# A change to a kernel

A Trainium2 kernel in raw Bass for eight cores. Each change is traced through the code before it is run; then its result is given, and at the end why.

## The inputs

From the reference program:

~~~python
D_MODEL = 1024
BATCH = 4
SEQ = 8192
DEPTH = 1
DEC_BATCH = 16
DEC_SEQ = 64
PAST_LEN = 1024
CHUNK = 64
POOL_WINDOWS = (2, 4, 8, 16)
N_POOL_GROUPS = len(POOL_WINDOWS)
POOL_WIDTH = D_MODEL // 2
POOL_GROUP_DIM = POOL_WIDTH // N_POOL_GROUPS
POOL_HIST = max(POOL_WINDOWS) - 1
GMLP_CHUNK = 128
N_GMLP_HEADS = 4
GMLP_WIDTH = D_MODEL - POOL_WIDTH
GMLP_HEAD_DIM = GMLP_WIDTH // N_GMLP_HEADS
MIX_WIDTH = POOL_WIDTH + GMLP_WIDTH
IN_WIDTH = POOL_WIDTH + 2 * GMLP_WIDTH
D_FF = 4 * D_MODEL
EPS = 1e-6
kernel_name = "hymba_pool_gmlp_stream_step"
def setup_inputs(seed: int = 0) -> dict:
    key = jax.random.key(seed)
    ks = jax.random.split(key, 16)
    f32 = jnp.float32
    nrm = lambda k, s, sc: jax.random.normal(k, s, f32) * sc
    return {
        "x_prompt": nrm(ks[0], (BATCH, SEQ, D_MODEL), 1.0),
        "x_sample": nrm(ks[1], (DEC_BATCH, DEC_SEQ, D_MODEL), 1.0),
        "state_pool": nrm(ks[2], (DEPTH, DEC_BATCH, POOL_HIST, POOL_WIDTH), 1.0),
        "norm1_g": 1.0 + nrm(ks[3], (DEPTH, D_MODEL), 0.02),
        "w_in": nrm(ks[4], (DEPTH, D_MODEL, IN_WIDTH), D_MODEL ** -0.5),
        "pool_w": nrm(ks[5], (DEPTH, N_POOL_GROUPS, POOL_GROUP_DIM, POOL_GROUP_DIM), POOL_GROUP_DIM ** -0.5),
        "pool_scale": 1.0 + nrm(ks[6], (DEPTH, POOL_WIDTH), 0.1),
        "gmlp_ws": nrm(ks[7], (DEPTH, N_GMLP_HEADS, GMLP_CHUNK, GMLP_CHUNK), GMLP_CHUNK ** -0.5),
        "gmlp_b": 1.0 + nrm(ks[8], (DEPTH, N_GMLP_HEADS, GMLP_CHUNK), 0.1),
        "w_out": nrm(ks[9], (DEPTH, MIX_WIDTH, D_MODEL), MIX_WIDTH ** -0.5),
        "norm2_g": 1.0 + nrm(ks[10], (DEPTH, D_MODEL), 0.02),
        "w_up": nrm(ks[11], (DEPTH, D_MODEL, D_FF), D_MODEL ** -0.5),
        "w_down": nrm(ks[12], (DEPTH, D_FF, D_MODEL), D_FF ** -0.5),
        "normf_g": 1.0 + nrm(ks[13], (D_MODEL,), 0.02),
    }
~~~

## The kernel

This version passes the check below. Parts that the changes do not touch are left out, as marked.

~~~python
import contextlib
import numpy as np
import concourse.bass as bass
import concourse.mybir as mybir
from concourse.bass_utils import run_bass_kernel_spmd
F32 = mybir.dt.float32
BF16 = mybir.dt.bfloat16
I32 = mybir.dt.int32
AF = mybir.ActivationFunctionType
ALU = mybir.AluOpType
NCORES = 8
D = 1024
NT = 3
TOK = NT * 128
TB = [0, 3, 6, 10, 14, 18, 22, 26, 30, 33]
UB = [0, 3] + list(range(6, 33, 2)) + [33]
NS, NU, NB = len(TB) - 1, len(UB) - 1, TB[-1]
LAST, LASTU, LASTB = NS - 1, NU - 1, NB - 1
AW = 16 + TOK
NRING = 5
NXB = 10
NHB = 3
NSTG = 2
EPS = 1e-6
RSQRT_MAGIC = 0x5f3759df
PORD = (3, 6, 2, 1, 5, 7, 4)
USES = {1: ((0, 0, 1), (1, 1, 1)), 2: ((1, 0, 1), (1, 1, -1)), 3: ((0, 1, 1), (1, 1, 1)), 4: ((0, 0, 1), (1, 0, 1)),
        5: ((0, 0, 1), (0, 1, -1)), 6: ((1, 1, 1),), 7: ((0, 0, 1),)}
COMBOS = ((3, (1, 0), (1, 1), 1), (6, (0, 0), (1, 0), 1), (1, (0, 0), (1, 1), -1), (7, (0, 1), (1, 1), 1), (4, (0, 1), (0, 0), 1))
UPO = (0, 2, 4, 6, 1, 3, 5, 7)
POOL_W = (2, 4, 8, 16)
C_INV, C_PSC, C_HIST, NCONST = 0, 64, 68, 196
def unit_of(t):
    return max(u for u in range(NU) if UB[u] <= t)
def tile_of(t):
    return max(j for j in range(NS) if TB[j] <= t)
def units_of(j):
    return [u for u in range(NU) if tile_of(UB[u]) == j]
def wide(u):
    return (UB[u + 1] - UB[u]) * 128
def chunks(u):
    return (4, 2) if wide(u) == 256 else (2, 4)
def squared(t):
    return tile_of(t) < 2 or tile_of(t) == LAST
class Sig:
    def __init__(self, name, step=1):
        self.name, self.step, self.n, self.sem, self.at = name, step, 0, None, {}
    def hit(self, *key):
        self.n += self.step
        self.at[key] = self.n
        return self.sem, self.step
class Eng:
    def __init__(self, e):
        self.e, self.seen = e, {}
    def wait_ge(self, sig, *key):
        if self.e is None:
            return
        v = sig.at[key]
        if self.seen.get(sig.name, 0) < v:
            self.e.wait_ge(sig.sem, v)
            self.seen[sig.name] = v
class Count:
    def op(self, *a, **k):
        return self
    matmul = transpose = activation = tensor_tensor = tensor_scalar = op
    scalar_tensor_tensor = tensor_copy = reciprocal = memset = op
    dma_start = then_inc = op
def opening():
    s = [("fill", 8, None), ("g1b", 0), ("g1b", 1),
         ("sq1", 0), ("fill", 6, ("x", 0)), ("fill", 2, ("sq", 0)), ("va1", 0), ("sr1", 0), ("rc1", 0), ("ap1", 0),
         ("fill", 3, ("rs", 0)),
         ("sq1", 2), ("va1", 2), ("trp1", 0), ("sq1", 1), ("va1", 1), ("sr1", 2), ("rc1", 2), ("ap1", 2), ("sqh",),
         ("sr1", 1), ("rc1", 1), ("ap1", 1), ("fill", 6, ("sq", 2)), ("vh", 0, 0, 0), ("fill", 5, ("rs", 2)),
         ("trp1", 2), ("sq1", 4), ("fill", 2, ("rs", 1)), ("trp1", 1), ("chh",), ("cc1", 4), ("ap1", 4), ("aph",),
         ("sq1", 3), ("vh", 0, 2, 0), ("vh", 0, 1, 0), ("wi", 0, 2), ("trp1", 4), ("wi", 0, 3), ("halot",),
         ("vh", 1, 1, 0), ("halom",), ("cc1", 3), ("ap1", 3), ("wi", 0, 0), ("trp1", 3), ("pl", 0, 0), ("wi", 0, 1),
         ("sq1", 5), ("cc1", 5), ("ap1", 5),
         ("vh", 1, 1, 1), ("vh", 1, 0, 0), ("vh", 0, 0, 1), ("vh", 1, 0, 1), ("vh", 0, 1, 1), ("vh", 0, 2, 1),
         ("pl", 0, 1), ("wi", 0, 4), ("trp1", 5), ("wi", 0, 5), ("pl", 0, 2), ("wi", 0, 6), ("vh", 1, 2, 0), ("pl", 0, 3), ("ah", 0),
         ("pw",), ("vh", 1, 2, 1), ("wi", 0, 7), ("wi", 1, 4), ("wi", 1, 5), ("wi", 1, 0), ("gm", 0, 0), ("mx", 0, 0), ("wi", 1, 1),
         ("gm", 0, 1), ("mx", 0, 1), ("wi", 1, 2), ("gm", 0, 2), ("mx", 0, 2), ("wi", 1, 3), ("gm", 0, 3), ("mx", 0, 3)]
    s += [("fold", 0, g) for g in range(4)] + [("pl", 1, 0)] + [("fold", 1, g) for g in range(4)]
    s += [("rl", 4), ("pl", 1, 1), ("wo", 0, 0, 0), ("wo", 0, 0, 1), ("ap2", 0), ("sq2", 0), ("wo", 0, 1, 0),
          ("wo", 0, 1, 1), ("va2", 0), ("ap2", 1), ("sq2", 1), ("wo", 0, 2, 0), ("va2", 1), ("trp2", 0),
          ("wo", 0, 2, 1), ("ap2", 2), ("sq2", 2), ("pl", 1, 2), ("wi", 1, 6), ("trp2", 1), ("wi", 1, 7), ("pl", 1, 3), ("ah", 1),
          ("va2", 2), ("trp2", 2), ("gm", 1, 0), ("mx", 1, 0),
          ("pup", 0, 0, 0, 0), ("gm", 1, 1), ("mx", 1, 1), ("pup", 0, 0, 0, 1), ("gm", 1, 2), ("mx", 1, 2),
          ("pup", 0, 0, 0, 2), ("gm", 1, 3), ("mx", 1, 3), ("pup", 0, 0, 0, 3), ("pup", 0, 0, 1, 0), ("pup", 0, 0, 1, 1), ("wo", 1, 0, 0),
          ("wo", 1, 0, 1), ("ap2", 3), ("sq2", 3), ("wo", 1, 1, 0),
          ("va2", 3), ("wo", 1, 1, 1), ("ap2", 4), ("sq2", 4), ("trp2", 3), ("wo", 1, 2, 0), ("va2", 4), ("wo", 1, 2, 1), ("ap2", 5),
          ("sq2", 5), ("trp2", 4), ("va2", 5), ("pup", 0, 0, 1, 2), ("trp2", 5),
          ("pup", 0, 0, 1, 3)]
    s += [("st", q) for q in range(4)]
    return s
def weave(steps, into):
    return [x for k, st in enumerate(steps) for x in [st] + into.get(k, [])]
def front(u):
    nb, t0 = UB[u + 1] - UB[u], UB[u]
    f = [[("v", u, n)] for n in range(nb)] + ([[("vc",)]] if u == LASTU else [])
    f += [[("wi", u, 0), ("wi", u, 1)], [("wi", u, 2), ("pl", u, 0), ("wi", u, 3)], [("pl", u, 1), ("wi", u, 4), ("wi", u, 5)],
          [("wi", u, 6), ("wi", u, 7), ("pl", u, 2)], [("pl", u, 3), ("ah", u)] + ([("so",)] if u == LASTU else []),
          [("gm", u, k) for k in range(4)] + [("mx", u, 0)], [("mx", u, 1), ("mx", u, 2)], [("mx", u, 3)]]
    w = []
    for n in range(nb):
        w += [[("wo", u, n, 0), ("wo", u, n, 1)] + ([("ap2", t0 + n)] if squared(t0) else []) + [("sq2", t0 + n)]]
    return f, w
def norm2(u):
    ts = range(UB[u], UB[u + 1])
    return [("va2", t) for t in ts] if squared(UB[u]) else [("ch2", u)] + [("ap2", t) for t in ts]
def xconv(u, c0, c1):
    return [[("xt", u, c), ("xc", u, c)] for c in range(c0, c1)]
def put(into, at, *lists):
    for k, x in enumerate(lists):
        into.setdefault(at + k, []).extend(x)
def pair_mid():
    s = []
    for c in range(4):
        for h in range(2):
            q = 4 * c + h
            s += [("pup", i, c, h, m) for i in range(2) for m in range(4) if (i, c) != (0, 0)] + [("rl", q + 5), ("st", q + 4)]
        for hh in range(2):
            q = 4 * c + 2 + hh
# ... lines 123 to 125 left out
    for i in range(2):
        for hh in range(2):
            s += [("pdn", i, 3, hh, n) for n in range(NT)]
            if i == 1:
                s += [("rl", 19 + hh)]
    at = {st: k for k, st in enumerate(s)}
    into = {}
    for c in range(4):
        downs = [st for st in s if st[0] == "pdn" and st[2] == c]
        for i in range(5):
            put(into, at[downs[2 * i + (3 if c == 0 else 1)]], [("bc", c, i), ("bs", c, i)])
    a = at[("pup", 1, 0, 0, 0)]
    put(into, a, [("xt", 2, 0), ("xt", 2, 1)])
    a = at[("pdn", 0, 0, 0, 0)]
    put(into, a, [("sq1", 6)], [("sq1", 7)], [("xc", 2, 0), ("xt", 2, 2)], [("xc", 2, 1), ("xt", 2, 3)], [("ch1", 2), ("sq1", 8)], [("dg", 2), ("sq1", 9)])
    a = at[("pdn", 0, 0, 1, 0)]
    put(into, a, [], [("ch1", 3)], [("xc", 2, 2), ("xt", 3, 0)], [], [("xc", 2, 3), ("xt", 3, 1)])
    put(into, at[("pup", 0, 1, 0, 1)], [], [], [], [("dg", 3)])
    spots = [k for k, st in enumerate(s) if st[0] in ("pup", "pdn")]
    k0 = spots.index(at[("pup", 0, 1, 0, 1)])
    for u in (2, 3):
        f, w = front(u)
        for part in f:
            put(into, spots[k0], part)
            k0 += 1
        put(into, spots[k0 - len(f) + 1], [("rb", u)])
        for c, k in enumerate((0, 1, 9, 10)):
            put(into, spots[k0 + k], [("xc", u + 1, c)] + ([("xt", u + 1, c + 2)] if c < 2 else []))
        if u == 3:
            put(into, spots[k0 - len(f)], [("xt", 4, 0), ("xt", 4, 1)])
        k0 += 4
        for part in w:
            put(into, spots[k0], part)
            k0 += 1
        put(into, spots[k0], [("ch2", u)])
        put(into, spots[k0 + 1], [("ap2", UB[u])])
        if u == 2:
            put(into, spots[k0 + 2], [("ap2", 7)])
        k0 += 8
    put(into, at[("pdn", 0, 3, 0, 0)], [("trp2", 6), ("ap2", 9)], [("trp2", 7)], [("trp2", 8)])
    put(into, at[("pdn", 0, 3, 1, 0)], [("trp2", 9)])
    put(into, at[("pdn", 0, 3, 1, 2)], [("sqf", 0), ("sqf", 1), ("sqf", 2), ("chf", 0)])
    put(into, at[("pdn", 1, 3, 0, 0)], [("apf", 0), ("ys", 0)], [("apf", 1), ("ys", 1)], [("apf", 2), ("ys", 2)],
        [("xl", 10), ("xl", 11), ("xl", 12)])
    return weave(s, into)
def period(j):
# ... lines 172 to 182 left out
    if j < LAST:
        tn = [t for t in range(TB[j + 1] + 2, TB[j + 2]) if t > 12]
        un = units_of(j + 1)
        put(into, 8, [("xl", t) for t in tn])
        for u, at in ((un[0], 17 if j == 2 else 8), (un[1], 26)):
            ts = range(UB[u], UB[u + 1])
            put(into, at, *[[("sq1", t)] for t in ts])
            put(into, at + 2, [("ch1", u)], [("dg", u)])
        put(into, 22 if j == 2 else 15, [("rb", un[0])])
        for c in range(4 if j > 2 else 0):
# ... lines 193 to 238 left out
NLOADS = 16 + 22 * 6 + 16
def build_nc():
    nc = bass.Bass("TRN2", target_bir_lowering=False, dynamic_dma_scratch_size=8192)
    def din(name, shape, dt=F32):
        return nc.dram_tensor(name, list(shape), dt, kind="ExternalInput").ap()
    def dout(name, shape, dt=F32):
        return nc.dram_tensor(name, list(shape), dt, kind="ExternalOutput").ap()
# ... lines 246 to 266 left out
    scr = nc.dram_tensor("scr", [16, 128, 8, 512], BF16, kind="Internal").ap()
    cmb = nc.dram_tensor("cmb", [8, 2, 128, 8, 512], BF16, kind="Internal").ap()
    TL = opening() + pair_mid()
# ... lines 270 to 272 left out
    for st in TL:
        if st[0] in ("ap1", "ap2", "aph"):
            hb_of[st] = len(hb_seq) % NHB
            hb_seq.append(st)
    with contextlib.ExitStack() as es:
        def sb(name, shape, dt):
            return es.enter_context(nc.sbuf_tensor(name, list(shape), dt))
        X = sb("X", [128, NXB, D], F32)
        XH = X[0:16, 6, :]
        HB = [sb(f"HB{j}", [128, D], BF16) for j in range(NHB)]
        HT = sb("HT", [128, 8, 256], BF16)
        H2T0 = sb("H2T0", [128, 8, 512], BF16)
        A = sb("A", [128, 4, AW], F32)
        PQ = [sb(f"PQ{j}", [128, AW], F32) for j in range(2)]
        DT = sb("DT", [128, 4, 256], BF16)
        UT = sb("UT", [128, 4, 256], BF16)
        V = sb("V", [128, 2, 512], BF16)
        S = sb("S", [128, 5, 16, 256], BF16)
        SFLAT = S[:].rearrange("p a k t -> p (a k t)")
        ST = SFLAT[:, 0:32 * TOK].rearrange("p (m t) -> p m t", t=TOK)
        S4 = S[:, 0:4, :, :].rearrange("p (f h) k t -> p f h k t", f=2)
        QUAD = {"A11": S[:, 0, :, :], "A21": S[:, 1, :, :], "A12": S[:, 2, :, :], "A22": S[:, 3, :, :], "E1": S[:, 4, :, :]}
        CB = [SFLAT[:, 12288 + 2048 * b:14336 + 2048 * b].rearrange("p (k c) -> p k c", c=512) for b in range(2)]
        G1B = SFLAT[:, 12288:14336].bitcast(F32)
        H2T = [H2T0[:, :, 0:TOK], SFLAT[:, 16384:16384 + 8 * TOK].rearrange("p (k t) -> p k t", t=TOK)]
        STG = [sb(f"STG{b}", [128, 512], F32) for b in range(NSTG)]
        VF = STG[0][:]
        HT0 = ST[:, 8:16, :]
        HTH = SFLAT[:, 0:128].rearrange("p (k t) -> p k t", t=16)
        DT0 = SFLAT[:, 14336:14336 + 4 * TOK].rearrange("p (k t) -> p k t", t=TOK)
        PWT = SFLAT[:, 15872:16384].rearrange("p (g c) -> p g c", g=4)
        ONE = SFLAT[0:1, 2304:2560].bitcast(F32)
        WIN = sb("WIN", [128, 3, 4096], BF16)
        WINC = WIN[:, 0:2, :].rearrange("p q (h k c) -> p q h k c", h=2, k=8)
        WINV = WIN[:, 2, :].rearrange("p (h k c) -> p h k c", h=2, k=8)
        WOUT = sb("WOUT", [128, 2, 8, 512], BF16)
        RING = [sb(f"RING{s}", [128, 8, 512], BF16) for s in range(NRING)]
# ... lines 310 to 313 left out
        GFB = sb("GFB", [128, D], F32)
        WARM = sb("WARM", [1, 1], F32)
        JUNK = sb("JUNK", [128, D], BF16)
        ONES = sb("ONES", [128, 128], F32)
        IDB = sb("IDB", [128, 128], BF16)
        PWF = S[:, 4, 12:16, :].rearrange("p k t -> p (k t)").bitcast(F32).rearrange("p (g c) -> p g c", g=4)
        CST = sb("CST", [128, NCONST], F32)
        PSC = CST[:, C_PSC:C_PSC + 4]
        INVC = CST[:, C_INV:C_INV + 64]
        HSA = CST[:, C_HIST:C_HIST + 128].rearrange("p (g s t) -> p g s t", s=2, t=16)
        WSMT = sb("WSMT", [128, 4, 128], BF16)
        WSMTS = sb("WSMTS", [128, 4, 128], BF16)
        BB = sb("BB", [128, 4, 128], F32)
        GT = PQ[0]
        KINDS = ("1", "2", "f", "h")
        SS = {k: sb("SS" + k, [128, 14], F32) for k in KINDS}
        RS = {k: sb("RS" + k, [128, 14], F32) for k in KINDS}
        VAR = {k: sb("VAR" + k, [128, 14], F32) for k in KINDS}
        NWT, NW2 = sb("NWT", [128, 14], F32), sb("NW2", [128, 14], F32)
        ps = es.enter_context(nc.psum_tensor("ps", [128, 8, 512], F32))
        ROW = ST[0:1, 0:6, :].rearrange("p a b -> p (a b)").bitcast(F32)
        WRAW = RING[4]
        sigs = {}
        def sig(name, step=1):
            sigs[name] = Sig(name, step)
            return sigs[name]
        P_FILL, P_G1, P_TR, P_WI, P_V, P_GM, P_WO = (sig("p_" + n) for n in ("fill", "g1", "tr", "wi", "v", "gm", "wo"))
        P_FOLD, P_HALO, P_UP, P_DN, P_DM = (sig("p_" + n) for n in ("fold", "halo", "up", "dn", "dm"))
        A_SQ, A_RT, A_HT, A_A, A_U, A_V, A_RE = (sig("a_" + n) for n in ("sq", "rt", "ht", "a", "u", "v", "re"))
        A_FOLD, A_HALO, A_Y, A_XC = (sig("a_" + n) for n in ("fold", "halo", "y", "xc"))
        D_SET, D_G1, D_BC, D_AC, D_PA, D_A, D_UF, D_RS, D_VA, D_HB, D_DT, D_AH = (sig("d_" + n) for n in ("set", "g1", "bc", "ac", "pa", "a", "uf", "rs", "va", "hb", "dt", "ah"))
        D_GT, D_MX, D_WO, D_ST, D_DN, D_Y, D_PW, D_C = (sig("d_" + n) for n in ("gt", "mx", "wo", "st", "dn", "y", "pw", "c"))
        XL = [sig(f"xl{b}", 16) for b in range(NXB)]
        XS = [sig(f"xs{b}", 16) for b in range(2)]
        YS = [sig(f"ys{b}", 16) for b in range(NXB)]
        YT = [sig(f"yt{b}", 16) for b in range(2 * NT)]
        RL = [sig(f"rl{s}", 16) for s in range(NRING)]
        RC = [sig(f"rc{s}", 16) for s in range(NRING)]
        SCS = [sig(f"scs{s}", 16) for s in range(NRING)]
        LD = {k: sig("ld_" + k, 16) for k in ("row", "g1c", "id", "xh", "w00", "w01", "w10", "w11", "w20", "w21", "cst", "pw", "wsa", "wsb",
                                              "bb", "wr0", "wr1", "wo0", "wo1", "g2", "wsc", "wsd", "gf")}
        XT = [sig(f"xt{b}", 16) for b in range(NSTG)]
        CBS = [sig(f"cbs{b}", 16) for b in range(2)]
        P_RB, A_RB, D_DG = sig("p_rb"), sig("a_rb"), sig("d_dg")
        OUT = [sig(f"out{k}", 16) for k in range(4)]
        def xb(t):
            return X[:, t % NXB, :]
        def xl(t):
            return XS[t] if t < 2 else XL[t % NXB]
        def rl(seq):
            return (RC if seq < 16 else RL)[seq % NRING]
        def hbuf(kind, *a):
            return HB[hb_of[(kind,) + a]]
        def ht(u):
            return (HT0, H2T[1])[u] if u < 2 else HT[:, :, 0:wide(u)]
        def h2t(j):
            return H2T[j] if j < 2 else H2T0[:, :, 0:(TB[j + 1] - TB[j]) * 128]
        def part(name, u):
            if u > 1:
                return {"DT": DT, "UT": UT, "MIXT": UT, "V": V}[name]
            if (name, u) == ("DT", 0):
                return DT0
            o = {"DT": (None, 16), "UT": (24, 20), "MIXT": (24, 20), "V": (4, 28)}[name][u]
            t = ST[:, o:o + 4, :]
            return t.rearrange("p a b -> p (a b)").rearrange("p (n c) -> p n c", c=512) if name == "V" else t
        def segs(u):
            if u == LASTU:
                return [(16, 0, 64), (96, 64, 64)]
            return [(16, 0, wide(u))]
        def prev(u):
            return 0 if u == 2 else u - 1
        def xrow(u):
            w = wide(u)
            return R1[u % 2][:, 0:w].rearrange("q (n t) -> q n t", t=128)
        def quads(j, m):
            if j == LAST:
                return ST[:, m, :]
            q, m4 = UPO[m // 4], m % 4
            return S4[:, q % 2, :, (q // 2) * 4 + m4, :]
        def shaped(j, o):
            return o[:, 0:TOK] if j == LAST else o.rearrange("p (h t) -> p h t", h=2)
        LHS = {3: "A11", 6: "E1", 2: "A21", 1: "E1", 5: "A11", 7: "A12", 4: "A22"}
        NEED = {3: None, 6: "E1", 2: "A21", 1: "E1b", 5: "A11", 7: "A12", 4: None}
        def sources(seq):
            gi, q = divmod(seq - 16, 22)
            if gi < 6 and q < 8:
                return [(slice(0, 8), scr[UPO[q]], ("s", UPO[q]))]
            if gi < 6:
                p, h = PORD[(q - 8) // 2], (q - 8) % 2
                if p in (2, 5):
                    o, kk = (8, 0) if p == 2 else (12, 4)
                    return [(slice(4 * r, 4 * r + 4), scr[o + 2 * h + r][:, kk:kk + 4, :], ("s", o + 2 * h + r)) for r in range(2)]
                return [(slice(0, 8), cmb[p, h], ("c", p, 2 * h + 1))]
            q = seq - 148
            return [(slice(0, 8), scr[q], ("s", q))]
        def src_of(seq):
            c, r = divmod(seq, 4)
            return (w_up[2 * c + r], 2 * c + r) if r < 2 else (w_down[r - 2, c], 8 + (r - 2) * 4 + c)
        stored = {src_of(q)[1]: q for q in range(16)}
        combo_at = {p: i for i, (p, _, _, _) in enumerate(COMBOS)}
        def slot_users(seq):
            if seq < 16:
                c, r = divmod(seq, 4)
                if r < 2:
                    return [(P_UP, ("p", 1, c, r, 3)), (SCS[seq % NRING], (src_of(seq)[1],))]
                return [(P_DN, ("p", 1, c, r - 2, NT - 1)), (SCS[seq % NRING], (src_of(seq)[1],)), (D_BC, (c, 4))]
            gi, q = divmod(seq - 16, 22)
            if gi < 6:
                return [(P_UP, (gi + 2, 4 * q + 3))] if q < 8 else [(P_DM, (gi + 2, PORD[(q - 8) // 2], (q - 8) % 2))]
            q = seq - 148
            return [(P_UP, (LAST, 4 * q + 3))] if q < 8 else [(P_DN, (LAST, (q - 8) // 4, (q - 8) % 4, NT - 1))]
        bank_of = {}
        def mlp_done(t):
            j = tile_of(t)
            return (D_DN, ("p", j, 3, 1, t - TB[j])) if j < 2 else (D_PA, (j, PORD[-1]))
        def pe_program(e, x):
            free = [(b, None) for b in range(8)]
            def take(key, evac):
                b, last = free.pop(0)
                if last is not None:
                    e.wait_ge(last[0], *last[1])
                bank_of[key] = b
                open_[key] = (b, evac)
                return ps[:, b, :]
            def bank(key):
                return ps[:, bank_of[key], :]
            def close(key):
                free.append(open_.pop(key))
            open_ = {}
            def win_ready(p, h):
                e.wait_ge(LD[f"w{p}{h}"], 0)
            def ht_ready(u, n):
                if u < 2:
                    e.wait_ge(A_HT, 1, UB[u] + n)
                else:
                    e.wait_ge(A_XC, u, chunks(u)[0] - 1)
            def h2_ready(j):
                for t in range(TB[j], TB[j + 1]):
                    e.wait_ge(A_HT, 2, t)
            fills = 0
            for st in TL:
                k = st[0]
                if k == "fill":
                    e.wait_ge(D_SET, "zero")
                    if st[2] is not None:
# ... lines 459 to 461 left out
                        elif what == "sq":
                            e.wait_ge(A_SQ, "1", t)
                        else:
                            e.wait_ge(D_RS, "1", t)
                    for _ in range(st[1]):
                        o = take(("fill", fills), (P_FILL, (fills,)))
# ... lines 468 to 488 left out
                elif k == "halot":
                    e.wait_ge(D_HB, "aph")
                    o = take(st, (A_HT, (0, 0))).bitcast(BF16)
                    for c in range(8):
# ... lines 493 to 658 left out
        def tail_pieces(n):
            return [(0, 512)] if n < NT - 1 else [(0, 256), (256, 512)]
        def act_program(e, x):
            def bank(key):
                return ps[:, bank_of[key], :]
            junk = [0]
            def square(kind, t, src, width, *key):
                p = src.shape[0]
                if junk[0]:
                    e.wait_ge(A_SQ, "j", junk[0])
                x.activation(out=JUNK[0:p, 0:width], in_=src, func=AF.Square,
                             accum_out=SS[kind][0:p, t:t + 1]).then_inc(*A_SQ.hit(*key))
                junk[0] += 1
                A_SQ.at[("j", junk[0])] = A_SQ.n
            e.wait_ge(D_SET, "one")
            x.dma_start(out=PWF[:, 0, :], in_=ident[:, :]).then_inc(*LD["id"].hit(0))
            x.activation(out=WARM[:], in_=ONE[0:1, 0:1], func=AF.Sqrt).then_inc(*A_RT.hit("warm"))
            for st in TL:
                k = st[0]
                if k == "sq1":
                    t = st[1]
                    e.wait_ge(xl(t), t)
                    if t >= NXB:
                        e.wait_ge(D_RS, "1", t - NXB)
                    square("1", t % NXB, xb(t), D, "1", t)
                elif k == "sq2":
# ... lines 685 to 687 left out
                    if t >= NXB:
                        e.wait_ge(D_RS, "2", t - NXB)
                    square("2", t % NXB, xb(t), D, "2", t)
                elif k == "sqf":
                    t = st[1]
                    sg, key = mlp_done(t)
                    e.wait_ge(sg, *key)
                    if t >= NXB:
                        e.wait_ge(D_RS, "f", t - NXB)
                    square("f", t % NXB, xb(t), D, "f", t)
                elif k == "sqh":
                    e.wait_ge(LD["xh"], 0)
                    e.wait_ge(D_SET, "ssh")
                    square("h", 0, XH, D, "h", 0)
                elif k == "sr1":
                    kind, t = "1", st[1]
                    e.wait_ge(D_VA, kind, t)
                    x.activation(out=RS[kind][:, t % NXB:t % NXB + 1], in_=VAR[kind][:, t % NXB:t % NXB + 1],
                                 func=AF.Sqrt).then_inc(*A_RT.hit(kind, t))
                elif k in ("trp1", "trp2"):
                    t, kind = st[1], int(k[3])
                    j = tile_of(t)
                    n = t - TB[j]
                    e.wait_ge(P_TR, kind, t)
                    if kind == 1:
                        dst = ht(j)
                        if j == 1:
                            e.wait_ge(P_FILL, nfill - 1)
# ... lines 716 to 726 left out
                    x.activation(out=dst[:, :, n * 128:n * 128 + 128],
                                 in_=bank(st).bitcast(BF16)[:, 0:1024].rearrange("p (k t) -> p k t", t=128),
                                 func=AF.Copy).then_inc(*A_HT.hit(kind, t))
                elif k == "halot":
                    e.wait_ge(P_TR, 0, 0)
                    x.activation(out=HTH[:], in_=bank(st).bitcast(BF16)[:, 0:128].rearrange("p (k t) -> p k t", t=16),
                                 func=AF.Copy).then_inc(*A_HT.hit(0, 0))
                elif k == "halom":
                    e.wait_ge(P_HALO, 0)
                    x.activation(out=A[:, :, 0:16], in_=bank(st)[:, 0:64].rearrange("p (m t) -> p m t", t=16),
# ... lines 737 to 769 left out
                elif k == "v" or (k == "vh" and st[3] == 1):
# ... lines 771 to 777 left out
                    else:
                        e.wait_ge(P_GM, prev(u), 3)
                        e.wait_ge(D_RS, "1", t)
                        dst = V[:, n, :]
                        if t == LASTB:
                            e.wait_ge(A_XC, LASTU, chunks(LASTU)[0] - 1)
                            dst = VF
                        x.activation(out=dst, in_=src, func=AF.Gelu_apprx_tanh, scale=RS["1"][:, t % NXB:t % NXB + 1]).then_inc(*A_V.hit(u, n))
                elif k == "fold":
                    hh, q = st[1], st[2]
# ... lines 788 to 810 left out
                elif k == "tl":
# ... lines 812 to 820 left out
                    e.wait_ge(D_VA, "t", n)
                    x.activation(out=RS[kd][:, 10:11], in_=VAR[kd][:, 10:11], func=AF.Sqrt).then_inc(*A_RT.hit("t", n))
                    e.wait_ge(D_RS, "t", n)
                    x.activation(out=xb(t)[:, 0:512], in_=xb(t)[:, 0:512], func=AF.Copy,
                                 scale=RS[kd][:, 10:11]).then_inc(*A_Y.hit(n))
                    e.wait_ge(A_Y, n)
                    x.dma_start(out=yall[t * 128:(t + 1) * 128, 0:512], in_=xb(t)[:, 0:512]).then_inc(*YT[n].hit(0))
        def dve_program(e, x):
            def bank(key):
                return ps[:, bank_of[key], :]
            def newton(kind, c0, c1, names):
                VR, Y = VAR[kind][:, c0:c1], RS[kind][:, c0:c1]
                N1, N2 = NWT[:, c0:c1], NW2[:, c0:c1]
                x.tensor_scalar(out=VR, in0=SS[kind][:, c0:c1], scalar1=1.0 / D, scalar2=EPS, op0=ALU.mult,
                                op1=ALU.add).then_inc(*D_C.hit("now"))
                e.wait_ge(D_C, "now")
                x.tensor_scalar(out=Y.bitcast(I32), in0=VR.bitcast(I32), scalar1=-0.5, scalar2=float(RSQRT_MAGIC), op0=ALU.mult,
                                op1=ALU.add).then_inc(*D_C.hit("now"))
                for r in range(3):
                    e.wait_ge(D_C, "now")
                    x.tensor_tensor(out=N1, in0=Y, in1=Y, op=ALU.mult).then_inc(*D_C.hit("now"))
                    e.wait_ge(D_C, "now")
                    x.scalar_tensor_tensor(out=N2, in0=N1, scalar=-0.5, in1=VR, op0=ALU.mult, op1=ALU.mult).then_inc(*D_C.hit("now"))
                    e.wait_ge(D_C, "now")
                    ins = x.scalar_tensor_tensor(out=Y, in0=N2, scalar=1.5, in1=Y, op0=ALU.add, op1=ALU.mult)
                    if r < 2:
                        ins.then_inc(*D_C.hit("now"))
                ins.then_inc(*D_RS.hit(*names[0]))
                for nm in names[1:]:
                    D_RS.at[nm] = D_RS.n
            def newton_col(kind, t):
                c = t % NXB
                VH, Y, N2 = VAR[kind][:, c:c + 1], RS[kind][:, c:c + 1], NWT[:, c:c + 1]
                x.tensor_scalar(out=VH, in0=SS[kind][:, c:c + 1], scalar1=-0.5 / D, scalar2=-0.5 * EPS, op0=ALU.mult,
                                op1=ALU.add).then_inc(*D_C.hit("now"))
                e.wait_ge(D_C, "now")
                x.tensor_scalar(out=Y.bitcast(I32), in0=VH.bitcast(I32), scalar1=-0.5,
                                scalar2=float(RSQRT_MAGIC - (1 << 30) - (1 << 22)), op0=ALU.mult,
                                op1=ALU.add).then_inc(*D_C.hit("now"))
                for r in range(3):
                    e.wait_ge(D_C, "now")
                    x.scalar_tensor_tensor(out=N2, in0=Y, scalar=VH, in1=Y, op0=ALU.mult, op1=ALU.mult).then_inc(*D_C.hit("now"))
                    e.wait_ge(D_C, "now")
                    ins = x.scalar_tensor_tensor(out=Y, in0=N2, scalar=1.5, in1=Y, op0=ALU.add, op1=ALU.mult)
                    if r < 2:
                        ins.then_inc(*D_C.hit("now"))
                ins.then_inc(*D_RS.hit(kind, t))
            def hb_free(st):
                at = hb_seq.index(st)
                if at >= NHB:
                    old = hb_seq[at - NHB]
                    if old[0] == "aph":
                        e.wait_ge(P_TR, 0, 0)
                    else:
                        e.wait_ge(P_TR, int(old[0][2]), old[1])
            def down_add(t, ps_, c0, c1):
                e.wait_ge(D_RS, "2", t)
                return x.scalar_tensor_tensor(out=xb(t)[:, c0:c1], in0=ps_, scalar=RS["2"][:, t % NXB:t % NXB + 1], in1=xb(t)[:, c0:c1],
                                              op0=ALU.mult, op1=ALU.add)
            prev_mx[0] = None
            x.memset(H2T0[:, 0:1, :], 0.0).then_inc(*D_SET.hit("zero"))
            x.memset(ONE[:], 1.0).then_inc(*D_SET.hit("one"))
            x.memset(ONES[:], 1.0).then_inc(*D_SET.hit("ones"))
            x.memset(WSMT[:], 0.0).then_inc(*D_SET.hit("wsm"))
            x.memset(WSMTS[:], 0.0).then_inc(*D_SET.hit("wsms"))
            x.memset(SS["h"][:], 0.0).then_inc(*D_SET.hit("ssh"))
            e.wait_ge(LD["id"], 0)
            x.tensor_copy(out=IDB[:], in_=PWF[:, 0, :]).then_inc(*D_SET.hit("id"))
            for st in TL:
                k = st[0]
                if k == "g1b":
                    h = st[1]
                    e.wait_ge(P_G1, h)
                    x.tensor_copy(out=G1B[:, h * 512:(h + 1) * 512], in_=bank(st)).then_inc(*D_G1.hit(h))
                elif k in ("va1", "va2"):
                    kind, t = k[2], st[1]
                    e.wait_ge(A_SQ, kind, t)
                    if kind == "2" and t >= NXB and squared(t - NXB):
                        sg, key = mlp_done(t - NXB)
                        e.wait_ge(sg, *key)
                    ins = x.tensor_scalar(out=VAR[kind][:, t % NXB:t % NXB + 1], in0=SS[kind][:, t % NXB:t % NXB + 1], scalar1=1.0 / D, scalar2=EPS,
                                          op0=ALU.mult, op1=ALU.add)
                    if kind == "1":
                        ins.then_inc(*D_VA.hit(kind, t))
                    else:
                        ins.then_inc(*D_C.hit("now"))
                        e.wait_ge(D_C, "now")
                        x.reciprocal(out=RS["2"][:, t % NXB:t % NXB + 1], in_=VAR["2"][:, t % NXB:t % NXB + 1]).then_inc(*D_RS.hit("2", t))
                elif k == "rc1":
                    kind, t = "1", st[1]
                    e.wait_ge(A_RT, kind, t)
                    x.reciprocal(out=RS[kind][:, t % NXB:t % NXB + 1], in_=RS[kind][:, t % NXB:t % NXB + 1]).then_inc(*D_RS.hit(kind, t))
                elif k == "wi" and st[1] >= 2:
                    u, m = st[1:]
                    w = wide(u)
                    src = bank(st)
                    e.wait_ge(P_WI, u, m)
                    e.wait_ge(A_RB, u)
                    if m < 4:
                        e.wait_ge(D_AH, u - 1)
                        if u < LASTU:
                            ins = x.tensor_tensor(out=A[:, m, 16:16 + w].rearrange("p (n t) -> p n t", t=128),
# ... lines 923 to 931 left out
                elif k == "dg":
                    u = st[1]
                    n, c0 = wide(u) // 128, UB[u] % NXB
                    e.wait_ge(D_RS, "1", UB[u + 1] - 1)
                    e.wait_ge(D_SET, "id")
                    if u > 3:
                        e.wait_ge(D_UF, u - 2, 3)
                    x.tensor_tensor(out=R1[u % 2][:, 0:n * 128].rearrange("p (n t) -> p n t", n=n), in0=IDB[:].unsqueeze(1).to_broadcast([128, n, 128]),
                                    in1=RS["1"][:, c0:c0 + n].unsqueeze(2).to_broadcast([128, n, 128]), op=ALU.mult).then_inc(*D_DG.hit(u))
                elif k == "bc":
                    c, i = st[1:]
# ... lines 943 to 946 left out
                    if n < 2:
                        e.wait_ge(P_WO, 0, NT - 1, 1)
                        e.wait_ge(D_HB, "ap1", 5)
                    else:
                        e.wait_ge(CBS[n % 2], *divmod(n - 2, 5))
                    sl = [RING[(4 * c + 2 + hh) % NRING][:, 4 * f:4 * f + 4, :] for hh, f in (a, b)]
                    x.tensor_tensor(out=CB[n % 2], in0=sl[0], in1=sl[1], op=ALU.add if sign > 0 else ALU.subtract).then_inc(*D_BC.hit(c, i))
                elif k == "ac":
                    j, name, q = st[1:]
# ... lines 956 to 975 left out
                elif k == "pa":
                    j, p = st[1:]
                    e.wait_ge(P_DM, j, p, 1)
                    for th, hh, sign in USES[p]:
                        for b in range(2):
                            t = TB[j] + 2 * th + b
                            e.wait_ge(D_HB, "ap2", t)
                            if p != PORD[0]:
                                e.wait_ge(D_PA, j, PORD[PORD.index(p) - 1])
                            dst = xb(t)[:, hh * 512:hh * 512 + 512]
                            ins = x.tensor_tensor(out=dst, in0=dst, in1=bank(("dm", j, p, b)), op=ALU.add if sign > 0 else ALU.subtract)
                    ins.then_inc(*D_PA.hit(j, p))
                elif k == "cc1":
                    e.wait_ge(A_SQ, "1", st[1])
                    newton_col("1", st[1])
                elif k == "chh":
                    e.wait_ge(A_SQ, "h", 0)
                    newton("h", 0, 1, [("h", 0)])
                elif k in ("ch1", "ch2", "chf"):
                    kind, u = k[2], st[1]
                    ts = range(UB[u], UB[u + 1])
                    for t in ts:
                        if kind == "1" and t >= NXB and unit_of(t - NXB) >= 2:
                            e.wait_ge(A_V, unit_of(t - NXB), t - NXB - UB[unit_of(t - NXB)])
                        if kind == "2" and t >= NXB and squared(t - NXB):
                            sg, key = mlp_done(t - NXB)
                            e.wait_ge(sg, *key)
                        e.wait_ge(A_SQ, kind, t)
                    c0 = ts[0] % NXB
                    newton(kind, c0, c0 + len(ts), [(kind, t) for t in ts])
                elif k == "ap1":
                    t = st[1]
                    e.wait_ge(D_G1, 1)
                    e.wait_ge(xl(t), t)
                    e.wait_ge(D_RS, "1", t)
                    hb_free(st)
                    x.scalar_tensor_tensor(out=hbuf(*st)[:], in0=xb(t), scalar=RS["1"][:, t % NXB:t % NXB + 1], in1=G1B[:], op0=ALU.mult,
                                           op1=ALU.mult).then_inc(*D_HB.hit(*st))
                elif k == "ap2":
# ... lines 1015 to 1021 left out
                    else:
                        e.wait_ge(D_RS, "2", t)
                        x.scalar_tensor_tensor(out=hbuf(*st)[:], in0=xb(t), scalar=RS["2"][:, t % NXB:t % NXB + 1], in1=G2B[:], op0=ALU.mult,
                                               op1=ALU.mult).then_inc(*D_HB.hit(*st))
                elif k == "aph":
                    e.wait_ge(D_RS, "h", 0)
                    e.wait_ge(D_G1, 1)
                    hb_free(st)
                    x.scalar_tensor_tensor(out=hbuf("aph")[0:16, :], in0=XH, scalar=RS["h"][0:16, 0:1], in1=G1B[0:16, :], op0=ALU.mult,
                                           op1=ALU.mult).then_inc(*D_HB.hit("aph"))
                elif k == "pw":
                    e.wait_ge(LD["pw"], 0)
# ... lines 1034 to 1037 left out
                elif k == "pl":
# ... lines 1039 to 1042 left out
                        e.wait_ge(LD["cst"], 0)
                    else:
                        e.wait_ge(D_AH, u - 1)
                        if u > 1:
                            e.wait_ge(P_WO, prev(u), wide(prev(u)) // 128 - 1, 1)
                    if prev_mx[0] is not None:
                        e.wait_ge(D_MX, *prev_mx[0])
                    W = 160 if u == LASTU else 16 + wide(u)
                    cur, sh = A[:, q, :], 1
                    for lvl in range(q + 1):
                        lo = 2 * sh - 1
                        dst = PQ[lvl % 2]
                        e.wait_ge(D_C, "now")
                        x.tensor_tensor(out=dst[:, lo:W], in0=cur[:, lo:W], in1=cur[:, lo - sh:W - sh],
                                        op=ALU.add).then_inc(*D_C.hit("now"))
                        cur = dst
                        sh *= 2
                    e.wait_ge(D_C, "now")
                    dt = part("DT", u)
                    if u == 0:
                        x.scalar_tensor_tensor(out=dt[:, q, :], in0=cur[:, 16:16 + TOK], scalar=1.0 / POOL_W[q], in1=A[:, q, 16:16 + TOK],
                                               op0=ALU.mult, op1=ALU.subtract).then_inc(*D_C.hit("now"))
                        x.tensor_tensor(out=T16, in0=cur[:, 16:32], in1=INVC[:, q * 16:(q + 1) * 16],
                                        op=ALU.mult).then_inc(*D_C.hit("now"))
                        e.wait_ge(D_C, "now")
# ... lines 1068 to 1084 left out
                elif k == "vc":
                    e.wait_ge(A_V, LASTU, 0)
                    x.tensor_copy(out=V[:, 0, :], in_=VF).then_inc(*D_C.hit("vcast"))
                    D_C.at[("now",)] = D_C.n
                elif k == "mx":
                    u, q = st[1], st[2]
# ... lines 1091 to 1098 left out
                    if npr > 0:
                        ins = x.tensor_tensor(out=GT[:, 0:npr * 128].rearrange("p (n c) -> p n c", c=128),
                                              in0=src[:, 0:npr * 128].rearrange("p (n c) -> p n c", c=128),
                                              in1=BB[:, q, :].unsqueeze(1).to_broadcast([128, npr, 128]), op=ALU.add)
                    if npr < nb:
                        ins = x.tensor_tensor(out=GT[:, npr * 128:nb * 128].rearrange("p (n c) -> p n c", c=64),
# ... lines 1105 to 1112 left out
                elif k == "wo":
# ... lines 1114 to 1116 left out
                    e.wait_ge(xl(t), t)
                    e.wait_ge(A_SQ, "1", t)
                    if u < 2:
                        e.wait_ge(D_HB, "ap1", t)
                    x.tensor_tensor(out=xb(t)[:, hh * 512:(hh + 1) * 512], in0=bank(st), in1=xb(t)[:, hh * 512:(hh + 1) * 512],
                                    op=ALU.add).then_inc(*D_WO.hit(u, n, hh))
                elif k == "pup":
                    i, c, half, m4 = st[1:]
# ... lines 1125 to 1147 left out
                elif k == "apf":
                    t = st[1]
                    e.wait_ge(D_RS, "f", t)
                    e.wait_ge(LD["gf"], 0)
                    x.scalar_tensor_tensor(out=xb(t), in0=xb(t), scalar=RS["f"][:, t % NXB:t % NXB + 1], in1=GFB[:], op0=ALU.mult,
                                           op1=ALU.mult).then_inc(*D_Y.hit(t))
                elif k == "tl":
# ... lines 1155 to 1157 left out
                    S = SS[kd]
                    pieces = tail_pieces(n)
                    e.wait_ge(A_SQ, "t", n, 0)
                    x.tensor_tensor(out=xb(t)[:, 0:512], in0=xb(t)[:, 0:512], in1=GFB[:, 0:512], op=ALU.mult).then_inc(*D_C.hit("now"))
                    x.tensor_scalar(out=S[:, 10:11], in0=S[:, 10:11], scalar1=D * EPS, scalar2=None, op0=ALU.add).then_inc(*D_C.hit("now"))
                    for pi, (c0, c1) in enumerate(pieces):
                        e.wait_ge(P_DN, "tl", n, pi)
                        down_add(t, bank(("tl", n, pi))[:, 0:c1 - c0], 512 + c0, 512 + c1).then_inc(*D_DN.hit("tl", n, pi))
                        if pi + 1 < len(pieces):
                            e.wait_ge(A_SQ, "t", n, 1 + pi)
                            e.wait_ge(D_C, "now")
                            x.tensor_tensor(out=S[:, 10:11], in0=S[:, 10:11], in1=S[:, 11 + pi:12 + pi], op=ALU.add).then_inc(*D_C.hit("now"))
                    lc = 10 + len(pieces)
                    e.wait_ge(A_SQ, "t", n, len(pieces))
                    e.wait_ge(D_C, "now")
                    x.tensor_scalar(out=VAR[kd][:, 10:11], in0=S[:, lc:lc + 1], scalar1=S[:, 10:11], scalar2=1.0 / D, op0=ALU.add,
                                    op1=ALU.mult).then_inc(*D_VA.hit("t", n))
                    e.wait_ge(A_RT, "t", n)
                    x.reciprocal(out=RS[kd][:, 10:11], in_=RS[kd][:, 10:11]).then_inc(*D_RS.hit("t", n))
                    e.wait_ge(D_RS, "t", n)
                    x.scalar_tensor_tensor(out=xb(t)[:, 512:1024], in0=xb(t)[:, 512:1024], scalar=RS[kd][:, 10:11], in1=GFB[:, 512:1024],
                                           op0=ALU.mult, op1=ALU.mult).then_inc(*D_Y.hit(t))
        prev_mx = [None]
        def pool_program(e, x):
            def load(dst, src, name):
                x.dma_start(out=dst, in_=src).then_inc(*LD[name].hit(0))
            def win(p, h):
                load(WIN[:, p, h * 2048:h * 2048 + 2048], w_in[p, h], f"w{p}{h}")
            def xload(t):
                x.dma_start(out=xb(t), in_=xall[t * 128:(t + 1) * 128, :]).then_inc(*xl(t).hit(t))
            def ring(seq):
                x.dma_start(out=RING[seq % NRING][:], in_=src_of(seq)[0]).then_inc(*rl(seq).hit(seq))
# ... lines 1190 to 1219 left out
            xload(9)
            e.wait_ge(A_SQ, "h", 0)
            e.wait_ge(D_HB, "aph")
            xload(6)
            for st in TL:
# ... lines 1225 to 1249 left out
        def sp_program(e, x):
# ... lines 1251 to 1295 left out
            for s in YS:
                if s.n:
                    e.wait_ge(s, list(s.at)[-1][0])
            for s in YT + OUT:
                e.wait_ge(s, 0)
# ... lines 1301 to 1303 left out
        for s in sigs.values():
            s.n = 0
            s.sem = es.enter_context(nc.semaphore(s.name))
        block = es.enter_context(nc.Block())
        @block.tensor
        def _(x):
            pe_program(Eng(x), x)
        @block.scalar
        def _(x):
            act_program(Eng(x), x)
        @block.vector
        def _(x):
            dve_program(Eng(x), x)
        @block.gpsimd
        def _(x):
            pool_program(Eng(x), x)
        @block.sync
        def _(x):
            sp_program(Eng(x), x)
    return nc
_NC_CACHE = {}
def kernel(x_prompt, x_sample, state_pool, norm1_g, w_in, pool_w, pool_scale, gmlp_ws, gmlp_b,
# ... lines 1326 to 1330 left out
    B, S, _ = x_prompt.shape
# ... lines 1332 to 1336 left out
    def cols(w, n):
        w = np.asarray(w, f32)[0]
        return cc(w.reshape(8, 128, n, 512).transpose(2, 1, 0, 3))
    wd = np.asarray(w_down, f32)[0].reshape(4, 8, 128, 2, 512).transpose(3, 0, 2, 1, 4)
    wi = np.asarray(w_in, f32)[0].reshape(8, 128, 3, 512)
# ... lines 1342 to 1380 left out
    rs = res.results
# ... lines 1382 to 1397 left out
~~~

## The check

Each version is built for the chip and then run in the instruction-level simulator with its race detector on. The run must end, and the outputs must be finite and agree with the reference within bounds. A version can fail by a data race, a semaphore race, a deadlock, NaN or inf, wrong values, a read of memory that it has not written, or a refusal by the build. The simulator fills memory that was never written with NaN and refuses most reads of bytes that still belong to an earlier tile.

## Change 1, to the kernel above

~~~diff
--- before.py
+++ after.py
@@ -70,11 +70,11 @@
          ("sq1", 0), ("fill", 6, ("x", 0)), ("fill", 2, ("sq", 0)), ("va1", 0), ("sr1", 0), ("rc1", 0), ("ap1", 0),
          ("fill", 3, ("rs", 0)),
          ("sq1", 2), ("va1", 2), ("trp1", 0), ("sq1", 1), ("va1", 1), ("sr1", 2), ("rc1", 2), ("ap1", 2), ("sqh",),
-         ("sr1", 1), ("rc1", 1), ("ap1", 1), ("fill", 6, ("sq", 2)), ("vh", 0, 0, 0), ("fill", 5, ("rs", 2)),
-         ("trp1", 2), ("sq1", 4), ("fill", 2, ("rs", 1)), ("trp1", 1), ("chh",), ("cc1", 4), ("ap1", 4), ("aph",),
-         ("sq1", 3), ("vh", 0, 2, 0), ("vh", 0, 1, 0), ("wi", 0, 2), ("trp1", 4), ("wi", 0, 3), ("halot",),
-         ("vh", 1, 1, 0), ("halom",), ("cc1", 3), ("ap1", 3), ("wi", 0, 0), ("trp1", 3), ("pl", 0, 0), ("wi", 0, 1),
-         ("sq1", 5), ("cc1", 5), ("ap1", 5),
+         ("sr1", 1), ("rc1", 1), ("ap1", 1), ("fill", 6, ("sq", 2)), ("vah",), ("vh", 0, 0, 0), ("fill", 5, ("rs", 2)),
+         ("trp1", 2), ("sq1", 4), ("va1", 4), ("srh",), ("fill", 2, ("rs", 1)), ("trp1", 1), ("sr1", 4), ("rc1", 4), ("ap1", 4), ("rch",),
+         ("aph",), ("sq1", 3), ("va1", 3), ("vh", 0, 2, 0), ("vh", 0, 1, 0), ("sr1", 3), ("wi", 0, 2), ("trp1", 4), ("rc1", 3), ("ap1", 3),
+         ("wi", 0, 3), ("halot",), ("vh", 1, 1, 0), ("halom",), ("sq1", 5), ("va1", 5), ("sr1", 5), ("wi", 0, 0), ("trp1", 3), ("pl", 0, 0),
+         ("wi", 0, 1), ("rc1", 5), ("ap1", 5),
          ("vh", 1, 1, 1), ("vh", 1, 0, 0), ("vh", 0, 0, 1), ("vh", 1, 0, 1), ("vh", 0, 1, 1), ("vh", 0, 2, 1),
          ("pl", 0, 1), ("wi", 0, 4), ("trp1", 5), ("wi", 0, 5), ("pl", 0, 2), ("wi", 0, 6), ("vh", 1, 2, 0), ("pl", 0, 3), ("ah", 0),
          ("pw",), ("vh", 1, 2, 1), ("wi", 0, 7), ("wi", 1, 4), ("wi", 1, 5), ("wi", 1, 0), ("gm", 0, 0), ("mx", 0, 0), ("wi", 1, 1),
@@ -142,7 +142,7 @@
     put(into, a, [], [("ch1", 3)], [("xc", 2, 2), ("xt", 3, 0)], [], [("xc", 2, 3), ("xt", 3, 1)])
     put(into, at[("pup", 0, 1, 0, 1)], [], [], [], [("dg", 3)])
     spots = [k for k, st in enumerate(s) if st[0] in ("pup", "pdn")]
-    k0 = spots.index(at[("pup", 0, 1, 0, 1)])
+    k0 = spots.index(at[("pup", 0, 1, 0, 3)])
     for u in (2, 3):
         f, w = front(u)
         for part in f:
@@ -699,8 +699,8 @@
                     e.wait_ge(LD["xh"], 0)
                     e.wait_ge(D_SET, "ssh")
                     square("h", 0, XH, D, "h", 0)
-                elif k == "sr1":
-                    kind, t = "1", st[1]
+                elif k in ("sr1", "srh"):
+                    kind, t = ("1", st[1]) if k == "sr1" else ("h", 0)
                     e.wait_ge(D_VA, kind, t)
                     x.activation(out=RS[kind][:, t % NXB:t % NXB + 1], in_=VAR[kind][:, t % NXB:t % NXB + 1],
                                  func=AF.Sqrt).then_inc(*A_RT.hit(kind, t))
@@ -848,23 +848,6 @@
                 ins.then_inc(*D_RS.hit(*names[0]))
                 for nm in names[1:]:
                     D_RS.at[nm] = D_RS.n
-            def newton_col(kind, t):
-                c = t % NXB
-                VH, Y, N2 = VAR[kind][:, c:c + 1], RS[kind][:, c:c + 1], NWT[:, c:c + 1]
-                x.tensor_scalar(out=VH, in0=SS[kind][:, c:c + 1], scalar1=-0.5 / D, scalar2=-0.5 * EPS, op0=ALU.mult,
-                                op1=ALU.add).then_inc(*D_C.hit("now"))
-                e.wait_ge(D_C, "now")
-                x.tensor_scalar(out=Y.bitcast(I32), in0=VH.bitcast(I32), scalar1=-0.5,
-                                scalar2=float(RSQRT_MAGIC - (1 << 30) - (1 << 22)), op0=ALU.mult,
-                                op1=ALU.add).then_inc(*D_C.hit("now"))
-                for r in range(3):
-                    e.wait_ge(D_C, "now")
-                    x.scalar_tensor_tensor(out=N2, in0=Y, scalar=VH, in1=Y, op0=ALU.mult, op1=ALU.mult).then_inc(*D_C.hit("now"))
-                    e.wait_ge(D_C, "now")
-                    ins = x.scalar_tensor_tensor(out=Y, in0=N2, scalar=1.5, in1=Y, op0=ALU.add, op1=ALU.mult)
-                    if r < 2:
-                        ins.then_inc(*D_C.hit("now"))
-                ins.then_inc(*D_RS.hit(kind, t))
             def hb_free(st):
                 at = hb_seq.index(st)
                 if at >= NHB:
@@ -892,22 +875,22 @@
                     h = st[1]
                     e.wait_ge(P_G1, h)
                     x.tensor_copy(out=G1B[:, h * 512:(h + 1) * 512], in_=bank(st)).then_inc(*D_G1.hit(h))
-                elif k in ("va1", "va2"):
-                    kind, t = k[2], st[1]
+                elif k in ("va1", "va2", "vah"):
+                    kind, t = (k[2], st[1]) if k != "vah" else ("h", 0)
                     e.wait_ge(A_SQ, kind, t)
                     if kind == "2" and t >= NXB and squared(t - NXB):
                         sg, key = mlp_done(t - NXB)
                         e.wait_ge(sg, *key)
                     ins = x.tensor_scalar(out=VAR[kind][:, t % NXB:t % NXB + 1], in0=SS[kind][:, t % NXB:t % NXB + 1], scalar1=1.0 / D, scalar2=EPS,
                                           op0=ALU.mult, op1=ALU.add)
-                    if kind == "1":
+                    if kind != "2":
                         ins.then_inc(*D_VA.hit(kind, t))
                     else:
                         ins.then_inc(*D_C.hit("now"))
                         e.wait_ge(D_C, "now")
                         x.reciprocal(out=RS["2"][:, t % NXB:t % NXB + 1], in_=VAR["2"][:, t % NXB:t % NXB + 1]).then_inc(*D_RS.hit("2", t))
-                elif k == "rc1":
-                    kind, t = "1", st[1]
+                elif k in ("rc1", "rch"):
+                    kind, t = ("1", st[1]) if k == "rc1" else ("h", 0)
                     e.wait_ge(A_RT, kind, t)
                     x.reciprocal(out=RS[kind][:, t % NXB:t % NXB + 1], in_=RS[kind][:, t % NXB:t % NXB + 1]).then_inc(*D_RS.hit(kind, t))
                 elif k == "wi" and st[1] >= 2:
@@ -985,12 +968,6 @@
                             dst = xb(t)[:, hh * 512:hh * 512 + 512]
                             ins = x.tensor_tensor(out=dst, in0=dst, in1=bank(("dm", j, p, b)), op=ALU.add if sign > 0 else ALU.subtract)
                     ins.then_inc(*D_PA.hit(j, p))
-                elif k == "cc1":
-                    e.wait_ge(A_SQ, "1", st[1])
-                    newton_col("1", st[1])
-                elif k == "chh":
-                    e.wait_ge(A_SQ, "h", 0)
-                    newton("h", 0, 1, [("h", 0)])
                 elif k in ("ch1", "ch2", "chf"):
                     kind, u = k[2], st[1]
                     ts = range(UB[u], UB[u + 1])
~~~

### Trace

1. The diff in order.
 - `opening()`: ("chh",) becomes ("vah",), ("srh",), ("rch",). The ("cc1", t) steps for t = 3, 4, 5 become va1/sr1/rc1. ("sq1", 5) moves ahead of ("wi", 0, 0). Touched: SS, VAR and RS of kinds "1" and "h"; D_VA, A_RT, D_RS, D_C.
 - `pair_mid()`: the start spot for units 2 and 3 moves from ("pup", 0, 1, 0, 1) to ("pup", 0, 1, 0, 3).
 - ACT: the `sr1` branch also takes `srh`, on column 0 of kind "h".
 - DVE: `newton_col` removed; `va1`/`va2` also takes `vah`; `if kind == "1"` becomes `if kind != "2"`; `rc1` also takes `rch`; branches `cc1` and `chh` removed.

2. Does the new step order change the PE's bank rotation? PE-relevant steps before: fill 6, vh 0 0 0, fill 5, trp1 2, fill 2, trp1 1, vh 0 2 0, vh 0 1 0, wi 0 2, trp1 4, wi 0 3, halot, vh 1 1 0, halom, wi 0 0, trp1 3. After: the same sequence. `take` and `close` run in the same order, so banks keep their numbers.

3. HB slots. The ap order before was 0, 2, 1, 4, aph, 3, 5, and it is still that. With `NHB = 3`, ap1 3 is entry 5 and waits for `P_TR` of ap1 1; trp1 1 stands earlier in the list. ap1 5 is entry 6 and waits for ap1 4's transpose; trp1 4 is earlier too. Nothing moves here.

4. The halo chain. `square("h", 0, XH, ...)` writes SS["h"][0:16, 0:1], after `e.wait_ge(D_SET, "ssh")` covered the memset of all 128 rows. `vah` waits `A_SQ, "h", 0`, reads column 0 on 128 partitions and hits `D_VA` under ("h", 0). `srh` waits that key, writes RS["h"][:, 0:1] and hits A_RT ("h", 0). `rch` waits that and hits D_RS ("h", 0), which `aph` waits for. Rows 16 to 127 hold sqrt(EPS), then its finite reciprocal. Every name has a writer first, and the operands are fp32 SBUF columns, legal on both engines.

5. Tiles 3, 4, 5. Can sr1 on ACT and rc1 on DVE block each other? ACT: sq1 4, srh, trp1 1, sr1 4, sq1 3, sr1 3, wi 0 2, trp1 4, and so on. DVE: va1 4, ap1 4's predecessors, rc1 4, ap1 4, rch, aph, va1 3, rc1 3, ap1 3, va1 5, pl 0 0, rc1 5. Each wait of the sr1 and rc1 steps names a step earlier in the one list, so these keyed waits form no cycle. VAR now holds the positive variance, which is what Sqrt wants. The load of tile 5 lies in left-out lines of `pool_program`.

6. What did the removed blocks carry besides their arithmetic? `newton` and `newton_col` hit `D_C` under "now": eight hits in `newton` (two, then 2 + 2 + 1 pairs: r = 0 and 1 hit three times each), six in `newton_col`. The old DVE order ran `chh` first, then cc1 4, cc1 3, cc1 5. So old D_C stood at 8, 14 and 20 by the time ("pl", 0, 0) came, before cc1 5.

7. Who hits D_C before ("pl", 0, 0) now? The set-up instructions hit D_SET: "zero", "one", "ones", "wsm", "wsms", "ssh", "id". g1b hits D_G1. va1 and vah hit `D_VA` through `if kind != "2"`. rc1 and rch hit D_RS. ap1 and aph hit D_HB. wi with u = 0 fails `st[1] >= 2`. fill, vh, halot, halom, trp1 and sq have no printed DVE branch. `va2`, `ch1`, `pw` and `mx` all come later in the list. The hit count is 0.

8. What does pl 0 0 wait for? The opening lines of that branch are partly left out; the printed part takes `e.wait_ge(LD["cst"], 0)` for u = 0, skips D_MX since `prev_mx[0] = None`, and enters `for lvl in range(q + 1)` with q = 0. Its first act is `e.wait_ge(D_C, "now")`, ahead of the tensor_tensor that would hit it. Which value does this wait use?

9. `wait_ge` takes `v = sig.at[key]`. `at` must be filled by a dry run: the PE block, built first, waits on `D_SET, "zero"`, which only the DVE program hits, and class `Count` with `if self.e is None: return` exists for that run. Between the runs stand `s.n = 0` and `s.sem = ...`; `s.at` is not emptied, nor could it be. So in the real build `D_C.at[("now",)]` still holds the dry run's last "now" value, the count after the whole program.

10. Size of that value. Every `newton` gives 8, pl 0 0 alone gives at least 2, each va2 gives 1, each `tl` several more: hundreds at the end. `self.seen.get("d_c", 0)` is 0, so a wait for that final count is emitted on DVE. No "now" hit has reset the key in the real run.

11. Can anything raise D_C to it? All printed D_C hits sit in `dve_program`, behind this wait in DVE's own stream. The semaphore stays at 0 and the VectorE queue, strict FIFO by the Trainium skill's PSUM page, cannot pass it. In the dry run the same wait returns early, so no KeyError flags it. In the passing kernel chh's first `tensor_scalar` reset "now" to 1 beforehand, which is what kept the stale value from being read.

12. Effects downstream: ap1 5 never runs, nor any mx or down add; PE then stops at trp1 5 and ACT at its evacuation. DVE waits on itself for ever.

13. The shifted spot in `pair_mid`. Each unit spans 10 + 4 + 2 + 8 = 24 spots. The first ap2 of unit 3 lands 41 spots after the start, now at about offset 44 counted from ("pup", 0, 1, 0, 0). The 16 pups of each of c = 1, 2, 3 alone make 48 before ("pdn", 0, 3, 0, 0), so trp2 8 still follows its ap2. Lines 123 to 125 are left out; the pdn steps there only add spots.

14. Weighing. Bank order, HB slots, the halo chain and the square-root steps hold together. The removal of Newton also removed the only "now" hits before the first pool step, whose wait then takes the dry run's final count. That is certain on every schedule and comes early, before any output. The only reserve is the four left-out lines at the head of `pl`, where a D_C hit would be out of place. The forecast is a deadlock on VectorE at ("pl", 0, 0).

Verdict before the run: it deadlocks (chance of passing: 4 in 100).

### Result

The version deadlocked.

~~~text
DeadlockException: Deadlock detected!
simulate(): machine quiescent with 5 timeline(s) still parked — deadlock:
  Core 0: DVE waits for an instruction of its own.
  Core 0: DVE is stuck at I-9360 (EventSemaphore, just before kernel.py:1033): d_c (Sem142) is 0 and must be >= 585. DVE I-9361 (TensorTensor, kernel.py:1033) would add 1, but comes 1 instruction after this wait, on the same engine; 584 more instructions would add to it.
  Core 0: SP is stuck at I-12735 (EventSemaphore, just before kernel.py:1238): rc4 (Sem180) is 0 and must be >= 16. PL I-12569 (DMACopy, kernel.py:1166) would add 16, but comes 1 instruction after I-12568, where PL is stuck; 2 more instructions would add to it.
  Core 0: PL is stuck at I-12568 (EventSemaphore, just before kernel.py:1166): p_fold (Sem107) is 0 and must be >= 8. PE I-474 (Matmult, kernel.py:564) would add 1, but comes 129 instructions after I-345, where PE is stuck; 7 more instructions would add to it.
  Core 0: PE is stuck at I-345 (EventSemaphore, just before kernel.py:485): d_hb (Sem132) is 6 and must be >= 7. DVE I-9371 (TensorScalarPtr, kernel.py:989) would add 1, but comes 11 instructions after I-9360, where DVE is stuck; 33 more instructions would add to it.
  Core 0: ACT is stuck at I-7888 (EventSemaphore, just before kernel.py:727): p_tr (Sem102) is 6 and must be >= 7. PE I-353 (Matmult, kernel.py:485) would add 1, but comes 8 instructions after I-345, where PE is stuck; 33 more instructions would add to it.
~~~

## Trying a fix

Steps 8 to 11 found this: DVE's d_c is 0 and must be >= 585, the dry run's final "now" count; I-9361 adds 1 behind the wait. A repair can restart "now" at the current count in each run; the head of `dve_program` covers every first reader.

~~~diff
--- before.py
+++ after.py
@@ -862,4 +862,5 @@
                                               op0=ALU.mult, op1=ALU.add)
             prev_mx[0] = None
+            D_C.at[("now",)] = D_C.n
             x.memset(H2T0[:, 0:1, :], 0.0).then_inc(*D_SET.hit("zero"))
             x.memset(ONE[:], 1.0).then_inc(*D_SET.hit("one"))
~~~

`D_C.n` is 0 at the head of either run, so the first "now" wait emits nothing, and no earlier D_C producer exists to wait for. Later hits set the key as before, and no count changes. The new square-root chains carry their own D_VA, A_RT and D_RS waits. What remains is a second fault that the deadlock hid, in the shifted spots of `pair_mid` or in left-out lines; that risk looks small. Chance of passing: 90 in 100.

The patched version passed the check.

The run confirms that the reset at the head of `dve_program` removes the deadlock, and that the shifted spot and the square-root steps pass together; the patched version was not run on a chip. The patch cures the fault: the first "now" wait has no printed earlier D_C increment to wait for, and the later waits keep their counts. It gives up no part of the change and adds no order.

## Why change 1 failed

A value recorded in the dry run is good for a key that is hit once, such as `D_SET`'s "zero", because the real run gives it the same count. The key "now" is hit again and again and must mean the latest hit, so the current run has to set it before it is read. `Eng.wait_ge` takes `v = sig.at[key]`, and `s.n = 0` clears the counter but not `at`. In the passing kernel the first `D_C.hit("now")` of `chh` replaced the old entry well before ("pl", 0, 0).

By the code a chip would hang too, since only later VectorE instructions raise d_c (not run).

The trace in hindsight. The forecast was right. Steps 7 to 11 decided it.

Step 6 is false: "eight hits in `newton`" should be 2 + 3 + 3 + 2 = 10, and "six in `newton_col`" should be 2 + 2 + 2 + 1 = 7. Its "8, 14 and 20" should be 10, 17 and 24, after `chh`, cc1 4 and cc1 3. Step 10 repeats the slip: "Every `newton` gives 8" should be 10. Neither changes the finding.

Step 2's "banks keep their numbers" holds for the steps of `opening()`, but the shifted spot in `pair_mid()` moves PE steps of units 2 and 3 past "pup" steps, so the order of `take` calls, and with it later bank numbers, can change. The first run stopped before those steps; the patched version passed with them.

Steps 8, 13 and 14 touch left-out lines, and step 9 infers the dry run. The message's values settle steps 8 and 9 and the reserve in step 14. Step 12's stops agree with the message.

To carry over. When a change removes instructions from a two-pass builder whose recorded wait values survive the dry run, check for each shared key such as "now" that a hit or a reset still comes before its first wait on the same engine.
